# A change to a kernel

A Trainium2 kernel in raw Bass. Each change is traced through the code before it is run; then its result is given, and at the end why.

## The inputs

From the reference program:

~~~python
D_MODEL = 1024
BATCH = 1
SEQ = 1024
DEPTH = 1
DEC_BATCH = 8
DEC_SEQ = 1
PAST_LEN = 512
PAGE_SIZE = 128
D_MIX = D_MODEL
D_GROUP = D_MIX // 4
HEAD_DIM = D_GROUP // 4
H_FOX = D_GROUP // HEAD_DIM
H_NSA = D_GROUP // HEAD_DIM
G_NSA = 2
H_MEM = D_GROUP // HEAD_DIM
D_FOX = H_FOX * HEAD_DIM
D_NSA = H_NSA * HEAD_DIM
D_POOL = D_GROUP
D_MEMX = H_MEM * HEAD_DIM
KV_NSA = G_NSA * HEAD_DIM
POOL_WINDOWS = (2, 4, 8, 16)
N_POOL_GROUPS = len(POOL_WINDOWS)
POOL_GW = D_POOL // N_POOL_GROUPS
POOL_BUF = max(POOL_WINDOWS) - 1
N_MEM = 256
NSA_BLOCK = 64
NSA_TOPN = 16
NSA_WINDOW = 512
NSA_CMP_HID = 256
Q_BLOCK = 128
FGT_BIAS_MEAN = 3.0
RMS_EPS = 1e-6
NEG_INF = -1e30
FORCE_SCORE = 1e4
D_IN = 3 * D_FOX + H_FOX + D_NSA + 6 * KV_NSA + 3 * H_NSA + D_POOL + D_MEMX + D_MIX
kernel_name = "hymba_fox_nsa_pool_decoder_step"
F32 = jnp.float32
_drawn_inputs = setup_inputs
def setup_inputs(seed: int = 0) -> dict:
    key = jax.random.key(seed)
    k = jax.random.split(key, 24)
    n_pages = PAST_LEN // PAGE_SIZE
    n_used = DEC_BATCH * n_pages
    n_phys = n_used + max(1, n_used // 4)
    w_buf = min(NSA_WINDOW, PAST_LEN)
    def nrm(kk, shape, s=1.0):
        return s * jax.random.normal(kk, shape, F32)
    return {
        "x_prompt": nrm(k[0], (BATCH, SEQ, D_MODEL)),
        "x_sample": nrm(k[1], (DEC_BATCH, DEC_SEQ, D_MODEL)),
        "cache_fox_kv": nrm(k[2], (DEPTH, n_phys, PAGE_SIZE, 2, H_FOX, HEAD_DIM)),
        "cache_fox_lf": jax.nn.log_sigmoid(FGT_BIAS_MEAN + nrm(k[3], (DEPTH, n_phys, PAGE_SIZE, H_FOX))),
        "cache_nsa_kv": nrm(k[4], (DEPTH, n_phys, PAGE_SIZE, 4, G_NSA, HEAD_DIM)),
        "state_nsa_win": nrm(k[5], (DEPTH, DEC_BATCH, w_buf, 2, G_NSA, HEAD_DIM)),
        "state_pool": nrm(k[6], (DEPTH, DEC_BATCH, POOL_BUF, D_POOL)),
        "cache_mem_kv": nrm(k[7], (DEPTH, DEC_BATCH, N_MEM, 2, H_MEM, HEAD_DIM)),
        "page_table": jax.random.permutation(k[8], n_phys)[:n_used].reshape(DEC_BATCH, n_pages).astype(jnp.int32),
        "mem_prompt": nrm(k[9], (BATCH, N_MEM, D_MODEL)),
        "norm_g": 1.0 + nrm(k[10], (DEPTH, D_MODEL), 0.05),
        "w_in": nrm(k[11], (DEPTH, D_MODEL, D_IN), D_MODEL ** -0.5),
        "b_fgt": FGT_BIAS_MEAN + nrm(k[12], (DEPTH, H_FOX), 0.5),
        "nsa_pe": nrm(k[13], (DEPTH, 2, NSA_BLOCK, HEAD_DIM), 0.1),
        "nsa_w1": nrm(k[14], (DEPTH, 2, NSA_BLOCK * HEAD_DIM, NSA_CMP_HID), (NSA_BLOCK * HEAD_DIM) ** -0.5),
        "nsa_w2": nrm(k[15], (DEPTH, 2, NSA_CMP_HID, HEAD_DIM), (NSA_CMP_HID / 2.0) ** -0.5),
        "pool_w": nrm(k[16], (DEPTH, N_POOL_GROUPS, POOL_GW, POOL_GW), POOL_GW ** -0.5),
        "pool_scale": 1.0 + nrm(k[17], (DEPTH, D_POOL), 0.1),
        "w_mem_kv": nrm(k[18], (DEPTH, D_MODEL, 2 * D_MEMX), D_MODEL ** -0.5),
        "w_out": nrm(k[19], (DEPTH, D_MIX, D_MODEL), D_MIX ** -0.5),
        "final_g": 1.0 + nrm(k[20], (D_MODEL,), 0.05),
    }
def setup_inputs(seed=0):
    import zlib
    import numpy as np
    out = dict(_drawn_inputs(seed))
    spreads = {}
    factors = {'cache_fox_lf': 4.847, 'nsa_pe': 4.883}
    for name, (base, spread) in spreads.items():
        noise = np.random.default_rng([zlib.crc32(name.encode()), seed]).standard_normal(out[name].shape)
        drawn = base * np.exp(spread * noise) if base else spread * noise
        out[name] = jnp.asarray(drawn.astype(out[name].dtype))
    for name, factor in factors.items():
        out[name] = (out[name] * factor).astype(out[name].dtype)
    return out
~~~

## The kernel

This version passes the check below. Parts that the changes do not touch are left out, as marked.

~~~python
from contextlib import ExitStack
import concourse.bass as bass
from concourse import mybir
F32 = mybir.dt.float32
F32R = mybir.dt.float32r
BF16 = mybir.dt.bfloat16
I32 = mybir.dt.int32
ALU = mybir.AluOpType
ACT = mybir.ActivationFunctionType
AX = mybir.AxisListType
P = 128
D = 1024
# ... lines 13 to 16 left out
NQ = T // P
H = 4
DH = 64
# ... lines 20 to 53 left out
def attention_units():
    mem = [("mem", j, i2, 0, 4) for i2 in range(NQ // 2) for j in range(2)]
# ... lines 56 to 58 left out
    return mem, fox, sorted(nsa, key=lambda u: -u[4])
MEM_U, FOX_U, NSA_U = attention_units()
UNITS = MEM_U + FOX_U + NSA_U
G0 = [0]
for _u in UNITS:
    G0.append(G0[-1] + 2 * ((_u[4] + 3) // 4))
def groups(u):
    return [(G0[u] + n, e, c) for n, (e, c) in
            enumerate((e, c) for e in range(2) for c in range(0, UNITS[u][4], 4))]
# ... lines 68 to 85 left out
O_AT = {"fox": 0, "mem": 2, "sel": 4, "win": 4, "pool": 6}
CHUNK = [0, 1, 6, 7, 2, 3, 4, 5]
Q_AT = {"mem": 2, "fox": 0, "sel": 0, "win": 0}
K_AT = {"mem": 6, "fox": 4, "sel": 4, "win": 6}
PHASE = [(0, len(MEM_U)), (len(MEM_U), len(MEM_U) + len(FOX_U)), (len(MEM_U) + len(FOX_U), len(UNITS))]
ZK = AT["z", 3]
KEY_SLOT = {(i, c): 2 * i + c for i in range(4) for c in range(2)}
def score_bank(u, e):
    return 2 * e + (u % 2 if UNITS[u][4] <= 4 else 0)
# ... lines 95 to 100 left out
def build(nc, x_p, x_s, c_fox, c_lf, c_nsa, st_win, st_pool, c_mem, ptab, mem_p, norm_g, w_in, b_f, pe_, w1,
# ... lines 102 to 104 left out
    with ExitStack() as ctx:
# ... lines 106 to 120 left out
        PP = sb("PP", [P, 4 * 1024])
        OB = sb("OB", [P, 4096 + NJ * (R_ALL + 1)])
        ident = sb("ident", [P, P])
# ... lines 124 to 163 left out
        def sums_at(u):
            if UNITS[u][0] == "mem":
                return KW[:, u % 2 * 256:(u % 2 + 1) * 256], VW[:, 0:256]
            return XT[:, u % 2 * P:(u % 2 + 1) * P], XT[:, 512:512 + P]
        def turned_p(u, e, b, n):
            c = (0 if UNITS[u][0] == "mem" else 2 * TT) + e * 1024 + b * P
# ... lines 170 to 175 left out
        slope_row = OB[:, 7296:7424]
        FG = OB[:, 7424:7424 + (NQ + 1) * 16].rearrange("p (t c) -> p t c", t=NQ + 1)
        hh = HH[:, 0:KC * TT].rearrange("p (k t) -> p k t", k=KC)
        hl = HL[:, 0:KC * TT].rearrange("p (k t) -> p k t", k=KC)
        woh, wol = hh[:, :, 0:D], hl[:, :, 0:D]
        mth, mtl = hh[:, :, T - NMEM:T], hl[:, :, T - NMEM:T]
        TH = WH[:, :, :, :].rearrange("p s k c -> p (s k c)")
        TL = WL[:, :, :, :].rearrange("p s k c -> p (s k c)")
        nat = NAT[:, :].rearrange("p (t c) -> p t c", t=NQ)
        vw = VW[:, :].rearrange("p (t c) -> p t c", t=NQ)
        kw = KW[:, :].rearrange("p (t c) -> p t c", t=4)
        oT = OB[:, 0:8192].rearrange("p (c t) -> p c t", c=KC)
        FT = OB[:, 4096:4096 + NJ * (R_ALL + 1)].rearrange("p (j r) -> p j r", j=NJ)
        xr = OB[:, 0:4096].rearrange("p (s c) -> p s c", s=4)
        xn = OB[:, 4096:6144].rearrange("p (s c) -> p s c", s=2)
        gbc = OB[:, 6144:7168]
        def pair_slot(q):
            if q < 16:
                where = PP[:, q * 256:(q + 1) * 256]
            elif 20 <= q < 28:
# ... lines 196 to 202 stand in the diff
        def bk(i):
            return PS[:, i, :]
        def flat(b0, blocks):
            if blocks <= 4:
                return bk(b0)[:, 0:blocks * P]
            return PS[:, b0:b0 + 2, :].rearrange("p a c -> p (a c)")[:, 0:blocks * P]
        G2 = NAT[:, 0:2048].rearrange("p (s c) -> p s c", s=2)
        gf = NAT[:, 2048:3072]
        XN8 = XC[:, 80:88]
        def ft_cols(n):
            return FT[:, :, R_PROMPT:R_ALL].rearrange("p j (g b n) -> p b g n j", g=2, b=NB)[:, n]
        def ft_prompt(par, g):
            return FT[par * DH:(par + 1) * DH, :, g * NCB:(g + 1) * NCB].rearrange("p j n -> p n j")
        def xt_pairs(par, g):
            return XT[g * DH:(g + 1) * DH, 0:T].rearrange("p (n j r) -> p r n j", n=NCB, r=2)[:, par]
        def nat_place(what, j):
            return {"memk": (nat, P * j), "memv": (nat, 256 + P * j), "foxk": (nat, P * j),
                    "foxv": (nat, 256 + P * j), "kc": (nat, 0), "vc": (nat, P), "ks": (nat, 256),
                    "vs": (nat, 384), "kw": (kw, 0), "vw": (vw, 0)}[what]
        def nat_free(eng, m):
# ... lines 223 to 260 left out
        s_pv = sem("s_pv")
        s_rb = sem("s_rb")
        s_rt = sem("s_rt")
# ... lines 264 to 276 left out
        s_pair = [sem(f"s_pair{n}") for n in range(NB)]
# ... lines 278 to 352 left out
        def _(pe):
            mm, tr = nc.tensor.matmul, nc.tensor.transpose
# ... lines 355 to 368 left out
            def item(i):
# ... lines 370 to 378 left out
                for k in range(KC):
                    last = tr(bk(2 * (i % 2) + k // 4)[:, (k % 4) * P:(k % 4) * P + rows],
                              src[:, k * P:(k + 1) * P], ident[0:rows, 0:rows])
                last.then_inc(s_itT, 1)
            def passes(out, lhs, rhs, k):
                mm(out, lhs[0], rhs[0], start=(k == 0), stop=False)
                mm(out, lhs[0], rhs[1], start=False, stop=False)
                return mm(out, lhs[1], rhs[0], start=False, stop=(k == KC - 1))
# ... lines 387 to 416 left out
            def natural(m):
# ... lines 418 to 421 left out
                for side, tiles in enumerate(halves):
                    out = job_a() if side == 0 else job_d()
                    for n, t in enumerate(tiles):
                        if what == "memk":
                            last = tr(out[:, n * P:(n + 1) * P], AUG[:, 6 + TILES[m][1], t * P:(t + 1) * P], ident[:, :])
                        elif what == "foxk":
                            last = tr(out[:, n * P:(n + 1) * P], AUG[:, 4 + TILES[m][1], t * P:(t + 1) * P], ident[:, :])
                        elif what in ("ks", "kw"):
                            slot = {"ks": 4, "kw": 6}[what]
                            for a in range(2):
                                last = tr(out[:, n * P + a * DH:n * P + a * DH + DH],
                                          AUG[0:DH, slot + a, t * P:(t + 1) * P], ident[0:DH, 0:DH])
                        else:
                            last = tr(out[:, n * P:(n + 1) * P], XT[:, t * P:(t + 1) * P], ident[:, :])
                    last.then_inc(s_TA if side == 0 else s_TD, 1)
            def scores(u):
                what, j, i, k0, nk = UNITS[u]
                done = u - 2 if nk <= 4 and u and UNITS[u - 1][4] <= 4 else u - 1
# ... lines 440 to 442 left out
                if what == "mem":
                    for a in range(2):
                        for e in range(2):
                            r = slice(e * DH, (e + 1) * DH)
                            last = mm(bk(score_bank(u, e))[:, a * NMEM:(a + 1) * NMEM],
# ... lines 448 to 455 left out
                for c, n, e in parts:
                    r = slice(e * DH, (e + 1) * DH)
                    mm(bk(score_bank(u, e) + c // 4)[:, 0:n * P], q[r, i * P:(i + 1) * P],
                       k[r, (k0 + c) * P:(k0 + c + n) * P], start=True, stop=False)
                for c, n, e in parts:
# ... lines 461 to 467 left out
                    last = mm(bk(score_bank(u, e) + c // 4)[:, 0:n * P], one, bias, start=False, stop=not inside[c])
                for c, n, e in parts:
                    for b in inside[c]:
                        last = mm(bk(score_bank(u, e) + c // 4)[:, (b - c) * P:(b - c + 1) * P], identb[:, :],
                                  masks[b][:, :], start=False, stop=(b == inside[c][-1]))
                last.then_inc(s_S, 1)
            def turn_p(u):
                pe.wait_ge(s_P, 2 * (u + 1))
                for g, e, c in groups(u):
                    if g >= 3:
                        pe.wait_ge(s_cD if g % 2 else s_cA, even(g - 2) if g % 2 else odd(g - 2))
                    for b in range(c, min(c + 4, UNITS[u][4])):
                        p0 = prob_slot(u) + e * 1024 + b * P
                        last = tr(bk(4 + g % 3)[:, (b - c) * P:(b - c + 1) * P], PP[:, p0:p0 + P], ident[:, :])
                    last.then_inc(s_pT, 1)
            def weigh_v(u):
                what, j, i, k0, nk = UNITS[u]
                pe.wait_ge(s_cD, even(G0[u + 1]))
                pe.wait_ge(s_cA, odd(G0[u + 1]))
                if u:
                    pe.wait_ge(s_on, u)
                wide = 2 if what == "mem" else 1
                for b in range(2 if what == "mem" else nk):
                    for e in range(2):
                        h, t = 2 * j + e, k0 + b
                        v = {"fox": nat[:, t, 256 + h * DH:256 + (h + 1) * DH],
                             "mem": nat[:, t, 256 + h * DH:256 + (h + 1) * DH],
                             "sel": nat[:, t, 384 + j * DH:384 + (j + 1) * DH],
                             "win": vw[:, t, j * DH:(j + 1) * DH]}[what]
                        if what == "mem":
                            p_ = turned_p(u, e, 0, 4).rearrange("p (a t c) -> p t a c", a=2, t=2)[:, b]
                        else:
                            p_ = turned_p(u, e, b, 1)
                        mm(bk(7)[e * DH:(e + 1) * DH, 0:wide * P], v, p_, start=(b == 0),
                           stop=(b == (1 if what == "mem" else nk - 1)))
                pe.wait_ge(s_rb, u + 1)
                for a in range(wide):
                    last = tr(bk(7)[:, (2 + a) * P:(3 + a) * P], sums_at(u)[0][:, a * P:(a + 1) * P], ident[:, :])
                last.then_inc(s_pv, 1)
# ... lines 507 to 529 stand in the diff
                out = job_d()
                tr(out[:, 0:NJ], pes[:, kind, :], ident[64:96, 64:96]).then_inc(s_TD, 1)
                jobs_taken()
                pe.wait_ge(s_fta, kind + 1)
                pe.wait_ge(s_ftd, kind + 1)
                for c in range(4):
                    n = 4 * kind + c
                    pe.wait_ge(s_w1[n % 2], 16 * (n // 2 + 1))
                    for jj in range(8):
                        j = 8 * c + jj
                        for e in range(2):
                            last = mm(bk(e)[:, 0:R_ALL + 1], w1s[:, n % 2, jj, e * P:(e + 1) * P], FT[:, j, :],
                                      start=(j == 0), stop=(j == NJ - 1))
                    last.then_inc(s_w1u, 1)
            def compress_out(kind):
                pe.wait_ge(s_hs, kind + 1)
                if kind == 0:
                    out = job_a()
                    for a in range(2):
                        mm(out[0:DH, 0:R_PROMPT], W2[:, 0, a, :], HS[:, a, 0:R_PROMPT], start=(a == 0), stop=(a == 1))
                    for g in range(2):
                        c0 = R_PROMPT + g * NB * SCB
                        for a in range(2):
                            last = mm(out[g * DH:(g + 1) * DH, 64:64 + NB * SCB], W2[:, 0, a, :],
                                      HS[:, a, c0:c0 + NB * SCB], start=(a == 0), stop=(a == 1))
                    last.then_inc(s_TA, 1)
                else:
                    out = job_d()
                    for h in range(H):
                        g = h // 2
                        for a in range(2):
                            mm(out[32 * h:32 * h + NCB, h * DH:(h + 1) * DH], HS[:, a, g * NCB:(g + 1) * NCB],
                               W2[:, 1, a, :], start=(a == 0), stop=(a == 1))
                    for g in range(2):
                        c0 = R_PROMPT + g * NB * SCB
                        for a in range(2):
                            last = mm(out[0:NB * SCB, 256 + g * DH:256 + (g + 1) * DH], HS[:, a, c0:c0 + NB * SCB],
                                      W2[:, 1, a, :], start=(a == 0), stop=(a == 1))
                    last.then_inc(s_TD, 1)
            def gates():
                taken(6)
                out = job_d()
                for t in range(NQ + 1):
                    rows = NB if t == NQ else P
                    last = tr(out[0:rows, t * 16:(t + 1) * 16], XT[0:16, t * P:t * P + rows], ident[0:16, 0:16])
                last.then_inc(s_TD, 1)
            def forget_t():
                pe.wait_ge(s_lf, 1)
                for half in range(2):
                    out = job_d()
                    for t in range(4):
                        last = tr(out[0:H, t * P:(t + 1) * P], lf[:, 4 * half + t, :], ident[:, :])
                    last.then_inc(s_TD, 1)
            def cmp_scores():
# ... lines 584 to 586 left out
                for i in range(NQ):
                    for j in range(2):
                        for e in range(2):
                            r = slice(e * DH, (e + 1) * DH)
                            last = mm(out[e][:, (2 * i + j) * NCB:(2 * i + j + 1) * NCB],
                                      AUG[r, j, i * P:(i + 1) * P], KCa[r, j, :], start=True, stop=True)
                last.then_inc(s_TD, 1)
            def cmp_turn():
                pe.wait_ge(s_cm, 1)
                for half in range(2):
                    out = job_a() if half == 0 else job_d()
                    for t in range(4 * half, 4 * half + 4):
                        last = tr(out[:, (t % 4) * P:(t % 4 + 1) * P], PP[:, 1024 + t * P:1024 + (t + 1) * P], ident[:, :])
                    last.then_inc(s_TA if half == 0 else s_TD, 1)
            def cmp_out():
                jobs_taken()
                for j in range(2):
                    for half in range(2):
                        out = job_a() if half == 0 else job_d()
                        mm(out, PP[:, 3072 + j * P:3072 + (j + 1) * P], PP[:, 2048 + half * 512:2560 + half * 512],
                           start=True, stop=True).then_inc(s_TA if half == 0 else s_TD, 1)
            def pool_last(j):
                taken(21 + j)
                out = job_d()
                tr(out[0:15, 0:P], PP[:, j * 1056 + T:j * 1056 + T + 15], ident[:, :]).then_inc(s_TD, 1)
            def pool_map(j):
                pe.wait_ge(s_pd, j + 1)
                for half in range(2):
                    out = job_a() if half == 0 else job_d()
                    for a in range(2):
                        r = slice(a * DH, (a + 1) * DH)
                        last = mm(out[r, :], PLW[r, j, :], POOLD[r, j, half * 512:(half + 1) * 512], start=True,
                                  stop=True)
                    last.then_inc(s_TA if half == 0 else s_TD, 1)
            def sample_new():
                for q in range(2):
                    out = job_a() if q == 0 else job_d()
                    for n in range(4):
                        last = tr(out[0:NB, n * P:(n + 1) * P], VS[:, 4 * q + n, :], ident[:, :])
                    last.then_inc(s_TA if q == 0 else s_TD, 1)
                out = job_a()
                for n in range(8):
                    last = tr(out[0:NB, n * DH:(n + 1) * DH], KNs[:, n, :], ident[DH:P, DH:P])
                last.then_inc(s_TA, 1)
            JOBS = [("A", 0, [(pg, 0) for pg in range(4)]), ("D", 0, [(pg, 1) for pg in range(4)]),
                    ("A", 1, [(pg, 0) for pg in range(4)]), ("D", 2, [(pg, 0) for pg in range(4)]),
                    ("A", 3, [(pg, a) for a in range(2) for pg in range(2)])]
            def keys_t(b):
                for jn, (side, br, blocks) in enumerate(JOBS):
# ... lines 636 to 647 left out
                    for n, (pg, a) in enumerate(blocks):
                        last = tr(out[:, n * P:(n + 1) * P], ring[:, br, pg * width + a * P:pg * width + a * P + P],
                                  ident[:, :])
                    last.then_inc(s_TA if side == "A" else s_TD, 1)
            def key_scores(b):
# ... lines 653 to 655 left out
                mm(PS[0:32, 0, :], QZF[:, 0, b, :], KT[0], start=first, stop=False)
                mm(PS[32:64, 0, :], QZN[:, b, :], KT[2], start=first, stop=end)
                mm(PS[64:96, 0, :], QZN[:, b, :], KT[3], start=first, stop=end)
                for a in range(2):
                    mm(PS[96:128, 0, 0:256], QZM[:, a, b, :], KT[4][:, a * 256:(a + 1) * 256],
                       start=(first and a == 0), stop=(end and a == 1))
                last = mm(PS[0:32, 0, :], QZF[:, 1, b, :], KT[1], start=False, stop=end)
                last.then_inc(s_sS, 1)
            def sample_keys():
# ... lines 665 to 677 left out
                for b in range(NB):
                    for a in range(2):
                        mm(PS[0:32, 4, 0:1], QZF[:, a, b, :], KNF[:, a, b:b + 1], start=(b == 0 and a == 0),
                           stop=(b == NB - 1 and a == 1))
                for b in range(NB):
                    mm(PS[32:64, 4, 0:1], QZN[:, b, :], KNS[:, b:b + 1], start=(b == 0), stop=(b == NB - 1))
                for b in range(NB):
                    mm(PS[64:96, 4, 0:1], QZN[:, b, :], KNW[:, b:b + 1], start=(b == 0), stop=(b == NB - 1))
                for b in range(NB):
                    last = mm(PS[0:32, 5, 0:SCB], QZN[:, b, :], KCs[:, b * SCB:(b + 1) * SCB], start=(b == 0),
                              stop=(b == NB - 1))
                last.then_inc(s_sS, 1)
            def sample_values():
# ... lines 691 to 695 left out
                for pg in range(NPG):
                    last = tr(out[:, pg * P:(pg + 1) * P], X[:, pg * P:(pg + 1) * P], ident[:, :])
                last.then_inc(s_TA, 1)
                out = job_d()
                tr(out[0:NB, 0:P], XN8[:, :], ident[:, :])
                tr(out[0:NB * SCB, P:P + 32], XC[0:32, 16:16 + NB * SCB], ident[0:32, 0:32]).then_inc(s_TD, 1)
                pe.wait_ge(s_psd, 1)
                out = job_a()
                for j in range(2):
                    last = tr(out[:, j * NB:(j + 1) * NB], PSUMS[:, j * P:(j + 1) * P], ident[0:NB, 0:NB])
# ... lines 706 to 708 left out
                for j in range(2):
                    for a in range(2):
                        last = mm(out[a * DH:(a + 1) * DH, j * NB:(j + 1) * NB], PLW[a * DH:(a + 1) * DH, j, :],
                                  PLT[a * DH:(a + 1) * DH, j, :], start=True, stop=True)
                last.then_inc(s_TD, 1)
            def values(b):
# ... lines 715 to 719 left out
                for pg in range(NPG):
                    for br, width, npg in ((0, 256, NPG), (1, P, NPG), (2, P, NPG), (3, 256, 2)):
                        if pg == 0:
                            pe.wait_ge(s_kv[br], (64 if br in (0, 1) else 16) * (NB + b + 1))
                        if pg >= npg:
                            continue
                        last = mm(PS[32 * br:32 * br + 32, 6 + p % 2, b % 2 * 256:b % 2 * 256 + width],
                                  PTs[:, pg, 32 * br:32 * br + 32], v_ring[br][:, pg * width:(pg + 1) * width],
                                  start=(pg == 0), stop=(pg == npg - 1))
                        if pg == npg - 1:
                            last.then_inc(s_vr, 1)
            def values_new():
                pe.wait_ge(s_ve, 3)
                mm(PS[0:32, 6, 0:256], PTn[:, 0:32], VNEW[:, 0:256], start=True, stop=True)
                mm(PS[32:64, 6, 0:P], PTn[:, 32:64], VNEW[:, 4 * P:5 * P], start=True, stop=False)
                mm(PS[32:64, 6, 0:P], PTc[:, :], VCs[:, :], start=False, stop=True)
                mm(PS[64:96, 6, 0:P], PTn[:, 64:96], VNEW[:, 5 * P:6 * P], start=True, stop=True).then_inc(s_vn, 1)
            def values_turn():
                pe.wait_ge(s_vt, 1)
                mm(bk(7)[0:DH, 0:96], OACC[:, :], SELM[:, :], start=True, stop=True).then_inc(s_vo, 1)
# ... lines 740 to 763 left out
            for step, n in STEPS:
# ... lines 765 to 780 left out
                elif step == "attend":
# ... lines 782 to 788 left out
                    else:
                        taken(20)
                        pe.wait_ge(s_kb, 1)
                        attend(len(MEM_U) + len(FOX_U), len(UNITS))
# ... lines 793 to 821 left out
        def _(act):
# ... lines 823 to 834 left out
            def copy(out, in_, scale=None):
                if scale is None:
                    return act1(out, in_, ACT.Copy)
                return act1(out, in_, ACT.Copy, scale=scale)
# ... lines 839 to 849 left out
            def hi(i):
# ... lines 851 to 853 left out
                dst = mth[:, :, i * P:(i + 1) * P] if i < 2 else hh[:, :, (i - 2) * P:(i - 2) * P + rows]
                copy(dst, src).then_inc(s_hi, 1)
            def take(m):
# ... lines 857 to 862 left out
                if what == "gate":
                    act.wait_ge(s_TD, mark["natural", 3][1])
                    copy(cut(XT[0:16, :]), PS[0:16, 3 * s:3 * s + 3, 0:CH]).then_inc(s_eva, 1)
                elif what == "z":
                    act1(cut(AUG[:, j, :]), PS[:, 3 * s:3 * s + 3, 0:CH], ACT.Silu).then_inc(s_eva, 1)
                elif what == "memk":
                    copy(AUG[0:DH, 6 + j, 0:NMEM], bk(4 + s)[0:DH, 0:NMEM]).then_inc(s_eva, 1)
                elif what == "memv":
# ... lines 871 to 873 left out
                    copy(XT[0:DH, 0:NMEM], bk(4 + s)[0:DH, 0:NMEM]).then_inc(s_eva, 1)
                elif what in QNI:
                    copy(QNs[:, QNI[what] + 2 * j, :], news, SCALE)
                    copy(cut(AUG[0:DH, 2 + j if what == "memq" else j, :]), src, SCALE).then_inc(s_eva, 1)
                elif what in KNI:
                    slot = {"foxk": 4 + j, "ks": 4, "kw": 6}[what]
                    copy(KNs[:, KNI[what] + 2 * j, :], news)
                    if what != "foxk":
                        copy(cut(AUG[DH:P, slot, :]), src)
                    copy(cut(AUG[0:DH, slot, :]), src).then_inc(s_eva, 1)
                else:
                    copy(VS[0:DH, VSI[what, j], :], news)
                    if what == "pool":
                        copy(cut(PP[0:DH, j * 1056 + 15:j * 1056 + 15 + TT]), src).then_inc(s_eva, 1)
                    else:
                        xt_free(act, m)
                        copy(cut(XT[0:DH, :]), src).then_inc(s_eva, 1)
            def hi_part(t):
                cols = NB if t == NQ else P
                act.wait_ge(s_g, t + 1)
                if t >= 2:
                    act.wait_ge(s_y, t - 1)
                gg = G2[:, t % 2, :].rearrange("p (k c) -> p k c", k=KC)[:, :, 0:cols]
                hv = TH[:, (1 - t % 2) * 1024:(2 - t % 2) * 1024].rearrange("p (k c) -> p k c", k=KC)[:, :, 0:cols]
                copy(hv, gg).then_inc(s_gh, 1)
            def out_hi(j0, j1):
                for j in range(j0, j1):
                    act.wait_ge(s_wo[j % 4], 16 * (j // 4 + 1))
                    copy(woh[:, :, j * P:(j + 1) * P], wo_raw(j)).then_inc(s_woh, 1)
            def take_chunk(m, c):
                if c == 2:
                    act.wait_ge(s_proj, m + 1)
                else:
                    act.wait_ge(s_zp, 2 * (m - ZK) + c + 1)
                act1(AUG[:, TILES[m][1], c * CH:(c + 1) * CH], bk(1 + c)[:, 0:CH],
                     ACT.Silu).then_inc(s_eva if c == 2 else s_zt, 1)
            def natural(m):
                what, j, _ = TILES[m]
                out = job()
                nat_free(act, m)
                n = {"memk": 1, "memv": 1, "kw": 2}.get(what, 4)
# ... lines 915 to 921 stand in the diff
                            if u >= 2:
                                act.wait_ge(s_pT, G0[u - 1])
                            c, nk = prob_slot(u) + e * 1024, UNITS[u][4]
                            if UNITS[u][0] == "mem":
                                for a in range(2):
                                    k = 4 * (u % 4) + 2 * e + a
                                    last = act1(PP[:, c + a * NMEM:c + (a + 1) * NMEM],
                                                bk(score_bank(u, e))[:, a * NMEM:(a + 1) * NMEM], ACT.Exp,
                                                bias=stat[:, k:k + 1], accum_out=stat[:, 16 + k:17 + k])
                            else:
                                k = 4 * (u % 4) + e
# ... lines 933 to 938 stand in the diff
                                n = min(4, UNITS[u - 1][4] - c)
                                act.wait_ge(s_pT, g + 1)
# ... lines 941 to 950 stand in the diff
            const(bfb[:, :], b_f.partition_broadcast(P))
            const(pes[:, :, :], pe_[0].rearrange("k (j r) d -> j k (r d)", r=2))
            const(W2[:, :, :, :], w2[0].rearrange("k (a p) d -> p k a d", p=P))
            const(PLW[:, :, :], pool_w[0].rearrange("(j a) c e -> (a c) j e", a=2))
            for a in range(2):
                const(PLS[a * DH:(a + 1) * DH, :, :],
                      pool_s.rearrange("o (j a e) -> o a j e", a=2, e=DH)[:, a].partition_broadcast(DH))
            for step, n in STEPS:
                if step == "item":
                    if n < 9:
                        square(n + 2)
                    hi(n)
                elif step == "project":
                    take(n)
                elif step == "natural":
                    natural(n)
                elif step == "pair" and n % 2 == 0:
                    out = job()
                    if n >= 8:
                        act.wait_ge(s_w1u, 4)
                    done(copy(ft_cols(n % 8), out.rearrange("p (g n j) -> p g n j", g=2, n=8)))
# ... lines 972 to 979 left out
                elif step == "compress":
# ... lines 981 to 983 left out
                    for par in range(2):
                        last = copy(ft_prompt(par, 0), xt_pairs(par, 0))
                    last.then_inc(s_fta, 1)
                    act.wait_ge(s_w1u, 4 * (n + 1))
                    for a in range(2):
                        link(copy(peb[:, a:a + 1], bk(a)[:, R_ALL:R_ALL + 1]))
# ... lines 990 to 992 left out
                elif step == "compressed":
                    if n == 0:
                        out = job()
                        for r in (slice(0, DH), slice(DH, P)):
                            copy(KCa[r, :, :], out[0:DH, 0:R_PROMPT].rearrange("p (g n) -> p g n", g=2))
                        done(copy(KCs[:, :], out[:, 64:64 + NB * SCB]))
# ... lines 999 to 1001 left out
                elif step == "cmp_turn":
                    out = job()
                    done(copy(PP[:, 2048:2560], out))
                elif step == "cmp_out":
                    for j in range(2):
                        out = job()
                        done(copy(oT[:, O_AT["sel"] + j, 0:512], out))
                elif step == "pool_map":
                    out = job()
                    done(copy(oT[:, O_AT["pool"] + n, 0:512], out))
                elif step == "sample_new":
                    out = job()
                    act.wait_ge(s_nst, 80)
                    done(copy(VNEW[:, 0:512], out[0:NB, :]))
                    out = job()
                    done(copy(KNEW, out[0:NB, :]))
                elif step == "sample_keys":
                    act.wait_ge(s_qz, 1)
                    for i in range(4):
                        for c in range(3):
                            take_chunk(ZK + i, c)
                            b = KEY_SLOT.get((i, c))
                            if b is not None:
                                for k in (0, 2, 4):
# ... lines 1026 to 1029 left out
                                    done(copy(KT[k], out))
                elif step == "sample_values":
# ... lines 1032 to 1041 left out
                    done(copy(PTs.rearrange("p g r -> p (g r)"), out))
                    hi_part(0)
                    out = job()
                    done(copy(PLT.rearrange("p j b -> p (j b)"), out[:, 0:2 * NB]))
# ... lines 1046 to 1060 left out
        def _(dve):
# ... lines 1062 to 1132 left out
            def natural(m):
# ... lines 1134 to 1137 left out
                dst, c = nat_place(what, j)
                done(v.tensor_copy(dst[:, n:2 * n, c:c + P], out[:, 0:n * P].rearrange("p (t c) -> p t c", c=P)))
            def negmax(u):
                nk = UNITS[u][4]
                dve.wait_ge(s_S, u + 1)
                for e in range(2):
                    if UNITS[u][0] == "mem":
# ... lines 1145 to 1151 left out
            def spread_sums(u):
                what, j, i, _, _ = UNITS[u]
                n = 4 if what == "mem" else 2
# ... lines 1155 to 1157 left out
                if u >= 2:
                    dve.wait_ge(s_pv, u - 1)
                link(v.reciprocal(r, stat[:, 16 + k:16 + k + n]))
                if what == "mem":
                    v.tensor_copy(sums_at(u)[0].rearrange("p (a e d) -> p e a d", a=2, e=2),
                                  r.rearrange("p (e a) -> p e a", e=2).unsqueeze(3)
                                  .to_broadcast([P, 2, 2, DH])).then_inc(s_rb, 1)
                    return
                if what != "fox":
                    g = H + 6 * j + (1 if what == "sel" else 2)
                    link(v.tensor_tensor(r, r, fga[:, i, g:g + 4:3], ALU.mult))
                v.tensor_copy(sums_at(u)[0].rearrange("p (e d) -> p e d", e=2),
                              r.unsqueeze(2).to_broadcast([P, 2, DH])).then_inc(s_rb, 1)
            def norm(u):
                what, j, i, _, _ = UNITS[u]
                w = 2 * P if what == "mem" else P
                dst = oT[:, O_AT[what] + j, i * w:(i + 1) * w]
                dve.wait_ge(s_rt, u + 1)
                if what in ("mem", "fox"):
                    v.tensor_tensor(dst, bk(7)[:, 0:w], sums_at(u)[1], ALU.mult).then_inc(s_on, 1)
                    return
                part = XT[:, 640 + u % 2 * P:640 + (u % 2 + 1) * P]
                v.tensor_tensor(part, bk(7)[:, 0:P], sums_at(u)[1], ALU.mult).then_inc(s_on, 1)
# ... lines 1181 to 1187 stand in the diff
                        spread_sums(u - 1)
                        for g, e, c in groups(u - 1):
                            if g % 2 == 0:
                                n = min(4, UNITS[u - 1][4] - c)
                                dve.wait_ge(s_pT, g + 1)
# ... lines 1193 to 1200 stand in the diff
                U = PP[:, j * 1056:j * 1056 + 15 + T]
                A, B = NAT[:, 2048:2048 + 15 + T], PP[:, 2112:2112 + 15 + T]
                n = 15 + T
                def add(out, a, lo_, shift, rows=slice(0, P)):
                    link(v.tensor_tensor(out[rows, lo_:n], a[rows, lo_:n], a[rows, lo_ - shift:n - shift], ALU.add))
                add(A, U, 1, 1)
                if j == 0:
                    add(B, A, 3, 2, slice(DH, P))
                    parts = ((0, A, 2), (1, B, 4))
                else:
                    add(B, A, 3, 2)
                    add(A, B, 7, 4)
                    add(B, A, 15, 8, slice(DH, P))
                    parts = ((0, A, 8), (1, B, 16))
                for a, S_, w in parts:
                    r = slice(a * DH, (a + 1) * DH)
                    v.scalar_tensor_tensor(out=POOLD[r, j, 16:T], in0=S_[r, 31:n], scalar=1.0 / w, in1=U[r, 31:n],
                                           op0=ALU.mult, op1=ALU.subtract)
                    link(v.tensor_tensor(POOLD[r, j, 0:16], S_[r, 15:31], rcnt[r, j, :], ALU.mult))
                    last = v.tensor_tensor(POOLD[r, j, 0:16], POOLD[r, j, 0:16], U[r, 15:31], ALU.subtract)
# ... lines 1221 to 1259 left out
            for step, n in STEPS:
# ... lines 1261 to 1277 left out
                elif step == "gates":
                    dve.wait_ge(s_pc, 2)
                    dve.wait_ge(s_cst, 96)
                    link(v.tensor_tensor(slope_row, slope_row, ident[:, :], ALU.mult))
# ... lines 1282 to 1430 left out
                elif step == "sample_values":
                    link(v.tensor_reduce(MH[:, :], ident[:, :].rearrange("p (q h) -> p h q", h=H), AX.X, ALU.add))
# ... lines 1433 to 1439 left out
                    perm = ident[:, :].rearrange("p (r b a o) -> p r o a b", r=4, b=NB, a=2)
# ... lines 1441 to 1529 left out
        def _(pool):
# ... lines 1531 to 1536 left out
            link(g.memset(ident[:, :], 0.0))
            link(g.affine_select(out=ident[:, :], in_=ident[:, :], compare_op=ALU.not_equal, fill=1.0, base=0,
# ... lines 1539 to 1567 left out
            link(g.tensor_copy(identb[:, :], ident[:, :]))
# ... lines 1569 to 1597 left out
            for n, pattern in enumerate(([[8, 128], [0, 8]], [[0, 128], [1, 8]])):
                link(g.iota(KBF[0:64, n, :], pattern=pattern, base=0, channel_multiplier=0,
                            allow_small_or_imprecise_dtypes=True))
                for r in (slice(0, 32), slice(32, 64)):
                    link(g.tensor_scalar(KBF[r, n, :], KBF[r, n, :], ident[r, r.start + n:r.start + n + 1], None, ALU.mult))
# ... lines 1603 to 1611 left out
        def _(sp):
# ... lines 1613 to 1622 left out
            def load_w(m):
                if m >= 2:
                    sp.wait_ge(s_split, m - 1)
                if m == AT["gate", 0]:
                    for dst, c, sem_ in ((slice(0, H), C_F, s_w[m % 2]), (slice(H, 16), C_G, s_wg)):
                        sp.dma_start(WR[:, m % 2, :, dst],
                                     win[:, c:c + dst.stop - dst.start].rearrange("(k p) c -> p k c", p=P)).then_inc(sem_, 16)
                    return
                what, _, c = TILES[m]
                src = (w_mem[0] if what in ("memk", "memv") else win)[:, c:c + P]
                sp.dma_start(WR[:, m % 2, :, :], src.rearrange("(k p) c -> p k c", p=P)).then_inc(s_w[m % 2], 16)
            def page(i):
                return sp.value_load(ptb[0:1, bass.ds(i, 1)], min_val=0, max_val=c_fox.shape[1] - 1)
            def load_pair(q):
                kind, n, half = q // 16, (q % 16) // 2, q % 2
                if q == 0:
                    sp.wait_ge(s_on, PHASE[0][1])
                if q == 20:
                    sp.wait_ge(s_nst, 32)
                if q >= 28:
                    sem_, val = mark["pair", 1, (q - 28) // 2]
# ... lines 1644 to 1653 stand in the diff
                    sp.wait_ge(s_w1u, n - 1)
                src = w1[0, kind, c * 1024:(c + 1) * 1024, :].rearrange("(j p) e -> p j e", p=P)
                sp.dma_start(w1s[:, n % 2, :, :], src).then_inc(s_w1[n % 2], 16)
            def store_nat(dst, what):
                sp.dma_start(dst, what).then_inc(s_nst, 16)
            def jobs_done(step, n):
                a, d = mark[step, n]
                sp.wait_ge(s_fA, a)
                sp.wait_ge(s_fD, d)
            sp.dma_start(ptb[:, :], ptab.rearrange("(o b) n -> o (b n)", o=1)).then_inc(s_pt, 16)
            for i in range(4):
                load_x(i)
            load_w(0)
            load_w(1)
            for i, m in zip(range(4, 11), (2, 3, 4, 5, None, None, None)):
                load_x(i)
                if m is not None and m < 4:
                    load_w(m)
            load_w(4)
            load_w(5)
            load_w(6)
# ... lines 1675 to 1732 left out
            sp.wait_ge(s_on, len(UNITS))
# ... lines 1734 to 1737 left out
            def load_lf(b):
                for pg in range(NPG):
                    pn = page(NPG * b + pg)
                    sp.dma_start(LFP[pg * NB + b:pg * NB + b + 1, :],
                                 c_lf[0, bass.ds(pn, 1)].rearrange("o t h -> o (t h)")).then_inc(s_lfp, 16)
# ... lines 1743 to 1746 left out
            def pages(b):
                return [page(b * NPG + pg) for pg in range(NPG)]
            def load_kv(b, br, kv, pn, slots):
                if br in (0, 1):
                    for pg in range(NPG):
                        if br == 0:
                            dst = slots[0][:, pg * 256:(pg + 1) * 256]
                            src = c_fox[0, bass.ds(pn[pg], 1), :, kv, :, :].rearrange("o t h d -> (o t) (h d)")
                        else:
                            dst = slots[1][:, pg * P:(pg + 1) * P]
                            src = c_nsa[0, bass.ds(pn[pg], 1), :, 2 + kv, :, :].rearrange("o t g d -> (o t) (g d)")
                        sp.dma_start(dst, src).then_inc(s_kv[br], 16)
                elif br == 2:
                    src = st_win[0, bass.ds(b, 1), :, kv, :, :].rearrange("o (t p) g d -> p (o t) (g d)", p=P)
                    sp.dma_start(slots[2][:, 0:512].rearrange("p (t c) -> p t c", t=4), src).then_inc(s_kv[2], 16)
                else:
                    src = c_mem[0, bass.ds(b, 1), :, kv, :, :].rearrange("o (t p) h d -> p (o t) (h d)", p=P)
# ... lines 1764 to 1771 left out
            for pg in range(NPG):
                sp.dma_start(LFT[:, pg * P:(pg + 1) * P],
                             LFR[pg * NB:(pg + 1) * NB, :].rearrange("b (h t) -> b h t", h=H)).then_inc(s_sd, 16)
            sp.dma_start(LFT[:, PAST:PAST + 1], lf[0:NB, NQ, :]).then_inc(s_sd, 16)
            for dst, c in ((GC[32:64, 0:1], 1), (GC[64:96, 0:1], 2), (GC[0:32, 1:2], 0)):
                sp.dma_start(dst, fga[0:NB, NQ, H + c:16:3]).then_inc(s_sd, 16)
# ... lines 1778 to 1864 left out
def kernel(**inputs):
# ... lines 1866 to 1870 left out
    for name in _INS:
        a = np.ascontiguousarray(inputs[name])
        arrays[f"in_{name}"] = a
        args.append(nc.dram_tensor(f"in_{name}", a.shape, mybir.dt.from_np(a.dtype), kind="ExternalInput").ap())
    for i, shape in enumerate(_OUTS):
        args.append(nc.dram_tensor(f"out_{i}", shape, F32, kind="ExternalOutput").ap())
# ... lines 1877 to 1879 left out
~~~

## The check

Each version is built for the chip and then run in the instruction-level simulator with its race detector on. The run must end, and the outputs must be finite and agree with the reference within bounds. A version can fail by a data race, a semaphore race, a deadlock, NaN or inf, wrong values, a read of memory that it has not written, or a refusal by the build. The simulator fills memory that was never written with NaN and refuses most reads of bytes that still belong to an earlier tile.

## Change 1, to the kernel above

~~~diff
--- before.py
+++ after.py
@@ -196,7 +196,7 @@
                 where = NAT[:, (q - 20) * 512 + 256:(q - 19) * 512]
             else:
                 where = VW[:, q % 4 * 256:(q % 4 + 1) * 256]
-            return where.rearrange("p (a c) -> p a c", a=2)
+            return where.rearrange("p (r c) -> p r c", r=2)
         w1s = PP[:, :].rearrange("p (s j e) -> p s j e", s=2, j=8)
         HS = KW[:, 0:2 * R_ALL].rearrange("p (a r) -> p a r", a=2)
         PS = ctx.enter_context(nc.psum_tensor("PS", [P, 8, 512], F32))
@@ -507,23 +507,25 @@
             def attend(u0, u1):
                 pe.wait_ge(s_fA, nA[0])
                 pe.wait_ge(s_fD, nD[0])
-                for u in range(u0, u1 + 1):
+                for u in range(u0, u1 + 2):
                     if u < u1:
                         scores(u)
-                    if u0 <= u - 1:
+                    if u - 2 >= u0:
+                        weigh_v(u - 2)
+                    if u0 <= u - 1 < u1:
                         turn_p(u - 1)
-                        weigh_v(u - 1)
                 pe.wait_ge(s_on, u1)
                 pe.wait_ge(s_cD, even(G0[u1]))
                 pe.wait_ge(s_cA, odd(G0[u1]))
             def pair_job(n, kind):
                 out = job_a() if n % 2 == 0 else job_d()
-                pe.wait_ge(s_pair[n], 128 * (kind + 1))
+                pe.wait_ge(s_pair[n], 64 * (kind + 1))
                 for a in range(2):
                     q = 16 * kind + 2 * n + a
                     for g in range(2):
-                        last = tr(out[:, (2 * g + a) * P:(2 * g + a + 1) * P],
-                                  pair_slot(q)[:, g, :], ident[:, :])
+                        for r in range(2):
+                            last = mm(out[r * DH:(r + 1) * DH, (2 * g + a) * P:(2 * g + a + 1) * P],
+                                      pair_slot(q)[:, r, g * DH:(g + 1) * DH], ident[:, :], start=True, stop=True)
                 last.then_inc(s_TA if n % 2 == 0 else s_TD, 1)
                 mark["pair", kind, n] = (s_TA, nA[0]) if n % 2 == 0 else (s_TD, nD[0])
             def compress(kind):
@@ -915,7 +917,7 @@
                 dst, c = nat_place(what, j)
                 copy(dst[:, 0:n, c:c + P], out[:, 0:n * P].rearrange("p (t c) -> p t c", c=P)).then_inc(s_fA, 1)
             def attend(u0, u1):
-                for u in range(u0, u1 + 1):
+                for u in range(u0, u1 + 2):
                     if u < u1:
                         for e in range(2):
                             act.wait_ge(s_nm, 2 * u + e + 1)
@@ -933,6 +935,10 @@
                                 last = act1(PP[:, c:c + nk * P], flat(score_bank(u, e), nk), ACT.Exp,
                                             bias=stat[:, k:k + 1], accum_out=stat[:, 16 + k:17 + k])
                             last.then_inc(s_P, 1)
+                    if u - 2 >= u0:
+                        w = 2 * P if UNITS[u - 2][0] == "mem" else P
+                        act.wait_ge(s_pv, u - 1)
+                        copy(sums_at(u - 2)[1][:, 0:w], bk(7)[:, 2 * P:2 * P + w]).then_inc(s_rt, 1)
                     if u0 <= u - 1 < u1:
                         for g, e, c in groups(u - 1):
                             if g % 2:
@@ -941,10 +947,6 @@
                                 if u - 2 >= u0:
                                     act.wait_ge(s_pv, u - 1)
                                 copy(turned_p(u - 1, e, c, n), bk(4 + g % 3)[:, 0:n * P]).then_inc(s_cA, 1)
-                    if u - 1 >= u0:
-                        w = 2 * P if UNITS[u - 1][0] == "mem" else P
-                        act.wait_ge(s_pv, u)
-                        copy(sums_at(u - 1)[1][:, 0:w], bk(7)[:, 2 * P:2 * P + w]).then_inc(s_rt, 1)
             def const(dst, src):
                 act.dma_start(dst, src).then_inc(s_cst, 16)
             act.dma_start(gbc, norm_g.partition_broadcast(P)).then_inc(s_gb, 16)
@@ -1181,7 +1183,7 @@
                 dve.wait_ge(s_on, u + 1)
                 link(v.tensor_tensor(dst, dst, part, ALU.add))
             def attend(u0, u1):
-                for u in range(u0, u1 + 1):
+                for u in range(u0, u1 + 2):
                     if u < u1:
                         negmax(u)
                     if u0 <= u - 1 < u1:
@@ -1193,8 +1195,8 @@
                                 if u - 2 >= u0:
                                     dve.wait_ge(s_pv, u - 1)
                                 v.tensor_copy(turned_p(u - 1, e, c, n), bk(4 + g % 3)[:, 0:n * P]).then_inc(s_cD, 1)
-                    if u - 1 >= u0:
-                        norm(u - 1)
+                    if u - 2 >= u0:
+                        norm(u - 2)
             def pool_mean(j):
                 dve.wait_ge(s_eva, 22 + j)
                 dve.wait_ge(s_nst, 80)
@@ -1644,10 +1646,8 @@
                     sp.wait_ge(sem_, val)
                 for a in range(2):
                     pg = page(NPG * n + 2 * half + a)
-                    for g in range(2):
-                        src = c_nsa[0, bass.ds(pg, 1), :, kind, g, :].rearrange("o (j r) d -> (o j) r d", r=2)
-                        dst = pair_slot(q)[a * DH:(a + 1) * DH, g, :].rearrange("p (r d) -> p r d", r=2)
-                        sp.dma_start(dst, src).then_inc(s_pair[n], 16)
+                    src = c_nsa[0, bass.ds(pg, 1), :, kind, :, :].rearrange("o (j r) g d -> (o j) r (g d)", r=2)
+                    sp.dma_start(pair_slot(q)[a * DH:(a + 1) * DH], src).then_inc(s_pair[n], 16)
             def load_w1(n):
                 kind, c = n // 4, n % 4
                 if n >= 2:
~~~

### Trace

1. Hunks in order.
   - `pair_slot` relabels its 256 columns as `(r c)`, still [128, 2, 128].
   - PE `attend` runs to `u1 + 1`, as scores(u), weigh_v(u-2), turn_p(u-1) (banks 0-3, 7, 4-6).
   - `pair_job` waits 64 per kind instead of 128, and four transposes become eight `mm` calls.
   - ACT `attend` gains a trip. The `s_rt` copy moves to u-2 and stands before the `s_cA` copies.
   - DVE `attend` gains a trip, and `norm` moves to u-2.
   - `load_pair` issues one DMA per page into `s_pair[n]` instead of two.

2. Trip bounds, with u0=0 and u1=U.
   - Trip 0: scores(0) only.
   - Trip 1: scores(1), turn_p(0); ACT and DVE copy unit 0.
   - Trip 2: scores(2), weigh_v(0), turn_p(1).
   - Trip U: weigh_v(U-2), turn_p(U-1).
   - Trip U+1: weigh_v(U-1) only, since `u0 <= u - 1 < u1` fails for u-1=U.
   - ACT gives rt(U-1) and DVE gives norm(U-1) in that same trip. `spread_sums` stays under the printed guard `u0 <= u - 1 < u1`. Each unit occurs once on each engine.

3. Does a cycle form in a middle trip, say u=5?
   - PE weigh_v(3) waits for the copies of groups below G0[4], for `s_on` 3 and for `s_rb` 4. The copies of unit 3 and spread_sums(3) are in trip 4, and norm(2) ends DVE trip 4.
   - norm(2) waits `s_rt` 3, which is ACT's rt(2) in trip 4, behind `s_pv` 3 from PE weigh_v(2) in trip 4.
   - ACT trip 5: exp(5), then `s_pv` 4 for rt(3), then copies of unit 4 after `s_pv` 4. PE issues weigh_v(3) before turn_p(4), so neither waits on later PE work.
   - With more than three groups, turn_p(4) waits for copies of its own early groups. Those need only `s_pT` and `s_pv` 4, both already reachable.
   - DVE reaches norm(3) after its copies, and ACT posts `s_rt` before its own copies. No cycle.

4. The score side is the first thing in every trip. negmax(u) needs scores(u). exp(u) needs negmax(u) and `s_pT` G0[u-1], i.e. turn_p(u-2), issued in PE trip u-1. The middle of the scores wait is left out, but its `done` names earlier units, whose exps come in earlier ACT trips. The order of scores against turn_p is as before, so the probability slots keep their protection.

5. Is turned_p, a single buffer, overwritten while weigh_v still reads it? At u=5 the copies of unit 4 go into the columns that weigh_v(3) reads. Both copy loops wait `if u - 2 >= u0: ... s_pv, u - 1`, i.e. 4. That count comes from the last transpose of weigh_v(3), and the Trainium skill's TensorE page says matmuls complete in program order. At a phase's first unit the guard skips the wait, but PE ended the previous phase on `s_on` u1, before any new `s_pT`. The overwrite is ordered.

6. `sums_at(u)[0]` has two slots by parity. spread_sums(4) in trip 5 overwrites unit 2's slot. Its `s_pv` wait is `u - 1` = 3 with u=4, so weigh_v(2) has finished. weigh_v(3), possibly running, reads the other parity. Neither KW for mem (0:256 and 256:512) nor XT (0:128 and 128:256) overlaps.

7. `sums_at(u)[1]` is single. rt(3) writes it after `s_pv` 4. weigh_v(3) began after `s_on` 3, so norm(2)'s read had ended. The chain DVE, PE, ACT covers it. Within `attend`, `part` at XT 640 is touched by DVE only, in the lines printed.

8. Bank 7: weigh_v(3) writes columns 0:128 or 0:256 and then from 256. ACT reads after `s_pv` 4, DVE after `s_rt` 4, PE writes again only after `s_on` 4. Two engines never have it together. The PSUM page makes any simultaneous pair on bank × quadrant an error, so this strict alternation is needed and is present.
   - Banks 4-6: for g=7 bank 5 was group 4's, and `s_cD` even(5) includes group 4. Groups of the preceding unit are covered by the same test, independently of where weigh_v stands.

9. `stat` has four unit slots, k=4*(u%4). The span in use is negmax(u) to spread_sums(u-1), unchanged by the diff. norm does not read stat.

10. The page loads. The slice `c_nsa[0, ds(pg,1), :, kind, :, :]` is [1, 128, 2, 64]. `o (j r) g d -> (o j) r (g d)` gives [64, 2, 128]. The g step is 64 elements and d runs 64, so the merge is one contiguous run. The destination `pair_slot(q)[a*DH:(a+1)*DH]` is [64, 2, 128], partitions 0-63 then 64-127. The partition stays in dim 0, so the DMA page's warning about later dims stepping partitions is not met. The whole slot is written: 2 × 64 partitions × 256 columns.

11. Counts: pair n of a kind has q = 16*kind+2n and +1, each with a=0,1, hence 4 DMAs × 16 = 64. The wait is 64 for kind 0 and 128 for kind 1. The old count was 8 × 16 = 128 per kind, consistent.
   - Can kind 1 increments fill the kind 0 wait early? The SP lines that place the load_pair calls are left out. The diff leaves calls and their waits alone and scales both sides by the same half, so the printed lines give no new meeting.

12. The matmul: lhsT `pair_slot(q)[:, r, g*64:(g+1)*64]` is [128, 64], rhs ident is [128, 128], output 64 partitions × 128 columns.
   - Out[r*64+d, p] = slot[p, r, g*64+d]. The old form stored (r d) in columns of plane g and transposed it to partition r*64+d. Equal content, same columns (2g+a)*128.
   - Eight outputs tile [128, 512] fully. Output starts are partitions 0 and 64, legal column positions.
   - Both operands are in SBUF and use the kernel's ordinary matmul path. Zeros of ident meet only finite, fully written cache values, so no NaN arises from a product. A product with 1.0 plus zeros keeps the value within fp32 matmul accuracy.

13. Does `start=True` on each of the eight damage an earlier one? The PSUM page says it clears bits over bank × quadrants, not data. Each group is one matmul with stop=True and nothing accumulates later. The copy waits the increment on the last, after all in order.

14. VW and NAT reuse: `mark["pair", kind, n]` still follows the increment of the last matmul, so q=28 waits until q=16 and 17 have been read. q=0 waits `s_on` of the mem phase, which comes after rt and norm of its last unit, so VW 0:256 and PP are quiet.

15. Weighing it: the riskiest new access is the copy of unit u-1 into single-buffered turned_p beside the delayed weigh_v(u-2). It is closed by `wait_ge(s_pv, u - 1)` on ACT and DVE. No fault follows from the printed lines. What remains open is any unseen reader of `s_pair` or of the old pair layout. The forecast is a pass.

Verdict before the run: it passes the check (chance of passing: 88 in 100).

### Result

The version passed the check. It also gave the right result on a Trainium2 chip.

## Why change 1 passed

A near version deadlocked:

~~~text
DeadlockException: Deadlock detected!
simulate(): machine quiescent with 15 timeline(s) still parked — deadlock:
  Core 0: DVE waits for PE, PE waits for DVE.
  The program has branches, so an instruction said to be still to come may never run.
  Core 0: DVE is stuck at I-7160 (TensorCopy, kernel.py:1196): s_pv (Sem136) is 8 and must be >= 9. PE I-1392 (Matmult, kernel.py:505) would add 1, but comes 21 instructions after I-1368, where PE is stuck; 47 more instructions would add to it.
[cut]
~~~

From that version to this one (the hunks that bear on the fault; 5 others are left out):

~~~diff
--- before.py
+++ after.py
@@ -511,8 +511,8 @@
                     if u < u1:
                         scores(u)
+                    if u - 2 >= u0:
+                        weigh_v(u - 2)
                     if u0 <= u - 1 < u1:
                         turn_p(u - 1)
-                    if u - 2 >= u0:
-                        weigh_v(u - 2)
                 pe.wait_ge(s_on, u1)
                 pe.wait_ge(s_cD, even(G0[u1]))
~~~

The riskiest place is the order inside PE's `attend`. The copies of unit u-1 on ACT and DVE wait `s_pv, u - 1`, posted by the end of `weigh_v(u - 2)`, because `turned_p` has one buffer. In `turn_p`, a group g >= 3 waits for the copy that empties its bank `4 + g % 3`, used last by group g-3. In a unit with more than three groups, from its fourth group on, that copy belongs to the same unit. So `weigh_v(u - 2)` must be issued before `turn_p(u - 1)`, as this version does.

The near version had the two calls the other way round. Its message fits: DVE's TensorCopy held `s_pv` at 8 and needed 9, so it was copying unit 9 and waiting for `weigh_v(8)`. The PE Matmult that would add 1, I-1392, comes 21 instructions after I-1368, where PE is stuck. PE is likely stuck in `turn_p(9)`, waiting for a copy of unit 9; the message does not name that wait.

The mem units, 0 to 7, did not deadlock because a mem unit has nk = 4, hence two groups, and its `turn_p` needs only copies of older units. Unit 8 is the first of its phase, so the guard `u - 2 >= u0` skips the `s_pv` wait of its copies. The rule comes from the code's waits and each engine's issue order. ACT's move of the `s_rt` copy is not needed to break this cycle.

The trace in hindsight. Step 3 decided it: `weigh_v(3)` is issued before `turn_p(4)`, and a unit with more than three groups waits for copies of its own early groups, which need `s_pv` 4. Its example, unit 4, is a mem unit with two groups, so the dangerous case was stated, not run by number. The lines of `prob_slot` are left out, as are the bodies of `even` and `odd` used in steps 3 and 8. Step 11 leaves open the placement of the `load_pair` calls. The result settles that doubt and the one about other readers of the pair layout for the simulator run, and the chip run gave right values.

To carry over. When a software pipeline is deepened by one stage, check on the issuing engine that the stage whose semaphore frees a single buffer stands before the stage that waits for copies into that buffer, and test it on a unit with more groups than rotating banks.
